# Reordering of gate sums and scatters, value-phase PSUM banks, gate and weight load order, the low-part split of p, and an early Sqrt in the layer norms

A Trainium2 kernel in raw Bass, reviewed for correctness before it was run.

## The reference

~~~python
import math
import jax, jax.numpy as jnp
from jax import lax
import numpy as np
D_MODEL = 2048
BATCH = 1
SEQ = 512
DEPTH = 1
P_DIM = 256
CONV_CH = 1024
CONV_WIDTH = 31
ATTN_HEADS = 8
ATTN_HEAD_DIM = 64
ATTN_V_DIM = 2 * ATTN_HEAD_DIM
Q_BLOCK = 128
N_BRANCHES = 2
PEER_HEADS = 8
PEER_N_KEYS = 128
PEER_N_EXPERTS = PEER_N_KEYS * PEER_N_KEYS
PEER_KEY_DIM = 256
PEER_HALF = PEER_KEY_DIM // 2
PEER_TOPK = 16
TOKEN_BLOCK = 128
LN_EPS = 1e-5
ALPHA = (2.0 * DEPTH) ** 0.25
BETA = (8.0 * DEPTH) ** -0.25
COL_CONV = 2 * CONV_CH
COL_Q = ATTN_HEADS * 2 * ATTN_HEAD_DIM
COL_K = ATTN_HEADS * 2 * ATTN_HEAD_DIM
COL_V = ATTN_HEADS * ATTN_V_DIM
COL_GATE = N_BRANCHES * D_MODEL
IN_COLS = COL_CONV + COL_Q + COL_K + COL_V + COL_GATE
SPLITS = (COL_CONV, COL_CONV + COL_Q, COL_CONV + COL_Q + COL_K, COL_CONV + COL_Q + COL_K + COL_V)
kernel_name = "hybrid_conv_diffattn_peer_deepnorm"
def lambda_init(layer_idx):
    return 0.8 - 0.6 * math.exp(-0.3 * layer_idx)
def layer_norm(x, g, b):
    xf = x.astype(jnp.float32)
    mu = jnp.mean(xf, axis=-1, keepdims=True)
    var = jnp.mean(jnp.square(xf - mu), axis=-1, keepdims=True)
    return ((xf - mu) * lax.rsqrt(var + LN_EPS)).astype(x.dtype) * g + b
def rms_norm(x, g):
    xf = x.astype(jnp.float32)
    ms = jnp.mean(jnp.square(xf), axis=-1, keepdims=True)
    return (xf * lax.rsqrt(ms + LN_EPS)).astype(x.dtype) * g
def alibi_slopes():
    return jnp.asarray(2.0 ** (-8.0 * np.arange(1, ATTN_HEADS + 1) / ATTN_HEADS), dtype=jnp.float32)
def conformer_conv(a, dw_w, dw_b, ln_g, ln_b, w_pw):
    h = a[..., :CONV_CH] * jax.nn.sigmoid(a[..., CONV_CH:])
    h = lax.conv_general_dilated(
        h, dw_w.astype(h.dtype), window_strides=(1,), padding=[(CONV_WIDTH - 1, 0)],
        dimension_numbers=('NWC', 'WIO', 'NWC'), feature_group_count=CONV_CH) + dw_b
    h = layer_norm(h, ln_g, ln_b)
    h = jax.nn.silu(h)
    return h @ w_pw
def diff_attention(q, k, v, lam, lam_init, subln_g, w_o, slopes):
    B, S, _ = q.shape
    nb = S // Q_BLOCK
    scale = ATTN_HEAD_DIM ** -0.5
    qb = q.reshape(B, nb, Q_BLOCK, ATTN_HEADS, 2, ATTN_HEAD_DIM).transpose(1, 0, 3, 4, 2, 5)
    kh = k.reshape(B, S, ATTN_HEADS, 2, ATTN_HEAD_DIM).transpose(0, 2, 3, 1, 4)
    vh = v.reshape(B, S, ATTN_HEADS, ATTN_V_DIM).transpose(0, 2, 1, 3)
    kpos = jnp.arange(S)
    def block(args):
        qblk, bi = args
        s = jnp.einsum('bhmqd,bhmkd->bhmqk', qblk, kh).astype(jnp.float32) * scale
        qpos = bi * Q_BLOCK + jnp.arange(Q_BLOCK)
        dist = qpos[:, None] - kpos[None, :]
        bias = -slopes[:, None, None] * dist.astype(jnp.float32)[None]
        s = jnp.where((dist >= 0)[None, None, None], s + bias[None, :, None], -jnp.inf)
        pr = jax.nn.softmax(s, axis=-1)
        a = pr[:, :, 0] - lam * pr[:, :, 1]
        return jnp.einsum('bhqk,bhkv->bhqv', a.astype(vh.dtype), vh)
    o = lax.map(block, (qb, jnp.arange(nb)))
    o = o.transpose(1, 0, 3, 2, 4).reshape(B, S, ATTN_HEADS, ATTN_V_DIM)
    o = rms_norm(o, subln_g) * (1.0 - lam_init)
    return o.reshape(B, S, ATTN_HEADS * ATTN_V_DIM) @ w_o
def peer(x, w_q, sub_keys, u_tab, v_tab):
    B, S, D = x.shape
    xt = x.reshape((B * S) // TOKEN_BLOCK, TOKEN_BLOCK, D)
    def block(xb):
        q = (xb @ w_q).reshape(TOKEN_BLOCK, PEER_HEADS, 2, PEER_HALF)
        s = jnp.einsum('thcd,hcnd->thcn', q, sub_keys).astype(jnp.float32)
        vals, idx = lax.top_k(s, PEER_TOPK)
        cand = vals[:, :, 0, :, None] + vals[:, :, 1, None, :]
        cand_ids = idx[:, :, 0, :, None] * PEER_N_KEYS + idx[:, :, 1, None, :]
        best, pos = lax.top_k(cand.reshape(TOKEN_BLOCK, PEER_HEADS, PEER_TOPK * PEER_TOPK), PEER_TOPK)
        ids = jnp.take_along_axis(cand_ids.reshape(TOKEN_BLOCK, PEER_HEADS, PEER_TOPK * PEER_TOPK), pos, axis=-1)
        g = jax.nn.softmax(best, axis=-1)
        u = u_tab[ids]
        v = v_tab[ids]
        h = jax.nn.gelu(jnp.einsum('td,thkd->thk', xb, u))
        w = (g * h.astype(jnp.float32)).astype(xb.dtype)
        return jnp.einsum('thk,thkd->td', w, v)
    return lax.map(block, xt).reshape(B, S, D)
def setup_inputs(seed: int = 0) -> dict:
    key = jax.random.key(seed)
    ks = jax.random.split(key, 32)
    f32 = jnp.float32
    L, D = DEPTH, D_MODEL
    def nrm(k, shape, scale):
        return jax.random.normal(k, shape, f32) * scale
    w_in = jnp.concatenate([
        nrm(ks[2], (L, D, COL_CONV), D ** -0.5),
        nrm(ks[3], (L, D, COL_Q + COL_K), D ** -0.5),
        nrm(ks[4], (L, D, COL_V), BETA * D ** -0.5),
        nrm(ks[5], (L, D, COL_GATE), D ** -0.5),
    ], axis=-1)
    return {
        "x": nrm(ks[0], (BATCH, SEQ, D), 1.0),
        "p": nrm(ks[1], (DEPTH, BATCH, SEQ, P_DIM), 1.0),
        "w_in": w_in,
        "b_gate": nrm(ks[6], (L, COL_GATE), 0.02),
        "conv_dw_w": nrm(ks[7], (L, CONV_WIDTH, 1, CONV_CH), CONV_WIDTH ** -0.5),
        "conv_dw_b": nrm(ks[8], (L, CONV_CH), 0.02),
        "conv_ln_g": 1.0 + nrm(ks[9], (L, CONV_CH), 0.02),
        "conv_ln_b": nrm(ks[10], (L, CONV_CH), 0.02),
        "conv_w_out": nrm(ks[11], (L, CONV_CH, D), BETA * CONV_CH ** -0.5),
        "attn_lambda_q1": nrm(ks[12], (L, ATTN_HEAD_DIM), 0.1),
        "attn_lambda_k1": nrm(ks[13], (L, ATTN_HEAD_DIM), 0.1),
        "attn_lambda_q2": nrm(ks[14], (L, ATTN_HEAD_DIM), 0.1),
        "attn_lambda_k2": nrm(ks[15], (L, ATTN_HEAD_DIM), 0.1),
        "attn_subln_g": 1.0 + nrm(ks[16], (L, ATTN_V_DIM), 0.02),
        "attn_w_o": nrm(ks[17], (L, COL_V, D), BETA * COL_V ** -0.5),
        "w_out": nrm(ks[18], (L, D, D), BETA * D ** -0.5),
        "ln1_g": 1.0 + nrm(ks[19], (L, D), 0.02),
        "ln1_b": nrm(ks[20], (L, D), 0.02),
        "peer_w_q": nrm(ks[21], (L, D, PEER_HEADS * PEER_KEY_DIM), D ** -0.5),
        "peer_sub_keys": nrm(ks[22], (L, PEER_HEADS, 2, PEER_N_KEYS, PEER_HALF), PEER_HALF ** -0.5),
        "peer_u": nrm(ks[23], (L, PEER_N_EXPERTS, D), D ** -0.5),
        "peer_v": nrm(ks[24], (L, PEER_N_EXPERTS, D), BETA),
        "ln2_g": 1.0 + nrm(ks[25], (L, D), 0.02),
        "ln2_b": nrm(ks[26], (L, D), 0.02),
        "ple_w_proj": nrm(ks[27], (L, P_DIM, D), BETA * P_DIM ** -0.5),
        "ple_w_gate": nrm(ks[28], (L, D, D), D ** -0.5),
        "ple_b_gate": nrm(ks[29], (L, D), 0.02),
    }
def reference(x, p, w_in, b_gate, conv_dw_w, conv_dw_b, conv_ln_g, conv_ln_b, conv_w_out,
              attn_lambda_q1, attn_lambda_k1, attn_lambda_q2, attn_lambda_k2, attn_subln_g, attn_w_o,
              w_out, ln1_g, ln1_b, peer_w_q, peer_sub_keys, peer_u, peer_v, ln2_g, ln2_b,
              ple_w_proj, ple_w_gate, ple_b_gate):
    B, S, D = x.shape
    slopes = alibi_slopes()
    for i in range(DEPTH):
        lam_init = lambda_init(i)
        proj = x @ w_in[i]
        a_conv, q, k, v, g_logits = jnp.split(proj, SPLITS, axis=-1)
        y_conv = conformer_conv(a_conv, conv_dw_w[i], conv_dw_b[i], conv_ln_g[i], conv_ln_b[i], conv_w_out[i])
        lam = (jnp.exp(jnp.sum(attn_lambda_q1[i] * attn_lambda_k1[i]).astype(jnp.float32))
               - jnp.exp(jnp.sum(attn_lambda_q2[i] * attn_lambda_k2[i]).astype(jnp.float32)) + lam_init)
        y_attn = diff_attention(q, k, v, lam, lam_init, attn_subln_g[i], attn_w_o[i], slopes)
        gates = jax.nn.sigmoid(g_logits + b_gate[i]).reshape(B, S, N_BRANCHES, D)
        mixed = gates[:, :, 0] * y_conv + gates[:, :, 1] * y_attn
        x = layer_norm(ALPHA * x + mixed @ w_out[i], ln1_g[i], ln1_b[i])
        x = layer_norm(ALPHA * x + peer(x, peer_w_q[i], peer_sub_keys[i], peer_u[i], peer_v[i]), ln2_g[i], ln2_b[i])
        e = p[i] @ ple_w_proj[i]
        x = x + jax.nn.sigmoid(x @ ple_w_gate[i] + ple_b_gate[i]) * e
    return x
_drawn_inputs = setup_inputs
def setup_inputs(seed=0):
    import zlib
    import numpy as np
    out = dict(_drawn_inputs(seed))
    spreads = {}
    factors = {'b_gate': 5.839,
     'conv_dw_b': 3.31,
     'conv_ln_g': 4.55,
     'conv_ln_b': 5.011,
     'attn_lambda_q2': 6.65,
     'attn_subln_g': 3.994,
     'ln2_g': 2.843,
     'ln2_b': 3.023,
     'ple_b_gate': 8.0}
    for name, (base, spread) in spreads.items():
        noise = np.random.default_rng([zlib.crc32(name.encode()), seed]).standard_normal(out[name].shape)
        drawn = base * np.exp(spread * noise) if base else spread * noise
        out[name] = __import__('jax').numpy.asarray(drawn.astype(out[name].dtype))
    for name, factor in factors.items():
        out[name] = (out[name] * factor).astype(out[name].dtype)
    return out
~~~

## The kernel before

This version passed the check below.

Parts that the change does not touch are left out, as marked.

~~~python
from contextlib import ExitStack
import concourse.bass as bass
from concourse import mybir
P = 128
F32 = mybir.dt.float32
F32R = mybir.dt.float32r
U32 = mybir.dt.uint32
ALU = mybir.AluOpType
ACT = mybir.ActivationFunctionType
AX = mybir.AxisListType
D = 2048
T = 512
TT = T // P
KD = D // P
CH = 1024
NH = 8
W = 31
NK = 128
TOPK = 16
PH = 8
ALPHA = 2.0 ** 0.25
LAM0 = 0.2
EPS = 1e-5
# ... lines 24 to 27 left out
U4 = 2 * PH
U5 = 128
U6 = 128
U7 = 2
# ... lines 32 to 37 left out
B5 = B4 + 2 * U4
B6 = B5 + 2 * U5
B7 = B6 + 2 * U6
B8 = B7 + 2 * U7
NB = B8 + 2 * U8
NU = NB // 2
AHEAD = 4
FIRST_GATE_TAIL = 3 * NH
TD = T - P
NX = 32
TU = TD - NX
NJ = P // NX
NP = PH * TOPK
NRT = 6
PRE = 10
POST = PRE + 8 * NRT
RING = 4
NXP = NP // NJ
NUP = NXP + NP
NTG = 24
TILE_DOTS = [j % 4 != 3 for j in range(32)]
POST_DOTS = [j % 5 != 4 and j < 20 for j in range(4 * (64 - POST))]
assert sum(TILE_DOTS) == NTG and NTG * NRT + sum(POST_DOTS) == NUP and NTG % RING == 0
assert NTG < NXP <= 2 * NTG
PUTS = 3 * NP
PUT_ROW = [6 + 154 * j // PUTS for j in range(PUTS)]
SUM_BLOCKS = 204
LEAD = 2
DVE_LO = B5 + 4 * PRE
C_BIAS, C_LNG, C_LNB, C_SLOPE, NCPAR = W, W + 1, W + 2, W + 3, W + 5
V_LN1G, V_LN1B, V_LN2G, V_LN2B, V_PLEB, V_BG, V_SUB = 0, 16, 32, 48, 64, 80, 112
NPV = 113
def build(nc, ws, xT, pT, cpar, pvec, lamT, keysT, u_tab, v_tab, out):
    out2 = out.rearrange("b t d -> (b t) d")
    gate_sp = nc.dram_tensor("gate_spill", (2 * KD, P, T), F32).ap()
    eg_sp = nc.dram_tensor("expert_spill", (NK, P, 2, TD), F32).ap()
    eg_flat = eg_sp.rearrange("k p c (t o) -> (k p c t) o", o=1)
    with ExitStack() as ctx:
        def sem(name):
            return ctx.enter_context(nc.semaphore(name))
        KB = 1024
        base = 16512
        size = 212832 - 64
        ctx.enter_context(nc.sbuf_tensor("arena", [P, size // 4], F32))
        def at(name, offset, shape, dt=F32):
            n = 4
            for s in shape[1:]:
                n *= s
            assert offset + n <= size, (name, offset + n, size)
            return nc.alloc_sbuf_tensor_at(name, shape, dt, offset=base + offset)
        o_raw, o_whi, o_wlo, o_ahi, o_alo, o_r, o_s, o_c = [
            k * KB for k in (0, 16, 32, 48, 80, 112, 144, 176)]
        raw = at("raw", o_raw, [P, 2, 2, 1024])
        whi = at("whi", o_whi, [P, 4, 1024], F32R)
        wlo = at("wlo", o_wlo, [P, 4, 1024], F32R)
        ahi = at("ahi", o_ahi, [P, KD, T], F32R)
        alo = at("alo", o_alo, [P, KD, T], F32R)
# ... lines 95 to 106 left out
        yacc = at("yacc", o_s + 24 * KB, [P, D])
        phi = at("phi", o_ahi + 24 * KB, [P, 2, T], F32R)
        plo = at("plo", o_ahi + 28 * KB, [P, 2, T], F32R)
        eT = at("eT", o_s, [P, KD, T])
        c = [o_c]
# ... lines 112 to 162 left out
        sq = small("sq", [P, 2, T])
        std = small("std", [P, T])
        rstd = small("rstd", [P, T])
        nrm = small("nrm", [P, 2, T])
        assert c[0] <= o_after_ln
        c[0] = o_after_ln
        gl = small("gl", [P, 2, 2, T])
        mt = small("mt", [P, T])
        xr = small("xr", [P, 2, T])
        msum = small("msum", [P, T])
        assert c[0] <= size
        keys = at("keys", o_after_ln, [P, 2 * PH, NK])
        c[0] = o_phase
        s4 = small("s4", [P, TT, NK])
        s4b = small("s4b", [P, TT, NK])
        cand = small("cand", [P, TT, TOPK * TOPK])
        assert c[0] <= o_after_ln
        c[0] = o_after_ln + 8 * KB
        qs = small("qs", [P, 2, T])
        assert c[0] <= size
        c[0] = o_s
        top = small("top", [P, 2, TT, TOPK])
# ... lines 185 to 200 left out
        gsum = small("gsum", [P, TT * PH])
        grcp = small("grcp", [P, TT * PH])
        assert c[0] <= o_c
        c[0] = o_phase
        gd = small("gd", [P, NP])
        idf = small("idf", [P, NP])
        idx = small("idx", [P, NP], U32)
        hd = small("hd", [P, NP])
        xg = small("xg", [P, 2, NXP])
        hx = small("hx", [P, NXP])
        goff = small("goff", [P, TD // P, NP], U32)
        gval = small("gval", [P, TD // P, NP])
        o_route = c[0]
        gflat = small("gflat", [P, TD // P, NP])
        gone = small("gone", [P, TD // P, NP])
        same = small("same", [P, 2, NP])
        xsrc = small("xsrc", [P, 2, NP])
        c[0] = o_route
        hg = small("hg", [P, 2, 2, 2, TD])
        wt = small("wt", [P, TD])
        o_route_end = c[0]
        c[0] = max(c[0], o_after_ln + 8 * KB)
        hst = small("hst", [P, 2, TD])
        msum2 = at("msum2", c[0] - 3 * KB, [P, T])
        o_p = c[0]
        assert c[0] <= size
        c[0] = o_p
        pin = small("pin", [P, 2, T])
        assert c[0] <= size
        c[0] = o_after_ln
        sig = small("sig", [P, 2, T])
        yT = small("yT", [P, 2, T])
        yn = small("yn", [P, 2, TT, P])
        assert c[0] <= size
        ps = [ctx.enter_context(nc.psum_tensor(f"bank{i}", [P, T], F32)) for i in range(4)]
        quad = ctx.enter_context(nc.psum_tensor("quad", [P, D], F32))
        ps += [quad[:, i * T:(i + 1) * T] for i in range(4)]
        ps_s, ps_t, ps_x, ps_o = ps[2:4], ps[4:6], ps[6], ps[7]
        raw_in = [sem("raw_in0"), sem("raw_in1")]
        hi_done = sem("hi_done")
# ... lines 241 to 316 left out
        def _(sp):
# ... lines 318 to 370 left out
            def expert_loads(first, n):
                with sp.Fori(0, n) as i:
                    for s in range(2):
                        load_unit(2 * i + first + (B4 // 2 + s), s)
            def load_hg(k, s):
                k2 = sp.snap(k * 2)
                sp.dma_start(hg[:, s], eg_sp[bass.ds(k2, 2)].rearrange("k p c t -> p k c t")
                             ).then_inc(hg_in[s], 16)
            expert_loads(0, U4 // 2 + POST)
            for k in range(2 * (64 - POST)):
                load_unit(B5 // 2 + 2 * POST + k, k % 2)
                if k == 2:
                    sp.dma_start(pin[:], pT).then_inc(p_in, 16)
                if k == 6:
                    for a in range(TD // P):
                        sp.wait_ge(put[a], 16 * NP)
                    for s in range(2):
                        sp.wait_ge(gelu_out[s], 16 * 4)
                    for s in range(2):
                        load_hg(s, s)
                if k in (9, 10):
                    sp.wait_ge(w_ok, 2 * (k - 7) - 2)
                    load_hg(k - 7, k - 9)
            def group_loads(g, first=False, hg_pairs=4):
                for k in range(8):
                    if first and k in (0, 2):
                        for s in range(2):
                            sp.wait_ge(gelu_out[s], 16 * (6 if k == 0 else U5 // 2))
                    if first and k == 0:
                        for pair in range(2):
                            sp.wait_ge(w_ok, 6 + 2 * pair)
                            load_hg(4 + pair, pair)
                    load_unit(g * 8 + (B6 // 2 + k), k % 2)
                    if k % 2 == 1 and k // 2 < hg_pairs:
                        sp.wait_ge(w_ok, g * 8 + (8 + k + 1))
                        load_hg(sp.snap(g * 4 + (6 + k // 2)), k // 2 % 2)
            group_loads(0, first=True)
            with sp.Fori(1, 14) as g:
                group_loads(g)
            group_loads(14, hg_pairs=2)
            for k in range(8):
                load_unit(B6 // 2 + 15 * 8 + k, k % 2)
            with sp.Fori(0, (U7 + U8) // 2 - 1) as i:
                for s in range(2):
                    load_unit(2 * i + (B7 // 2 + s), s)
            for s in range(2):
                sp.wait_ge(out_done[s], 16 * KD // 2)
        @block.gpsimd
        def _(pool):
            nc.gpsimd.memset(ones[:], 1.0)
            nc.gpsimd.memset(eps[:], EPS)
            nc.gpsimd.memset(zero[:], 0.0)
            nc.gpsimd.iota(gcol[:], [[P, TD // P]], base=TD, channel_multiplier=1,
# ... lines 424 to 428 left out
            nc.gpsimd.iota(nd[:], [[1, T]], base=-(T - P), channel_multiplier=-1,
                           allow_small_or_imprecise_dtypes=True)
            pool.drain()
            nc.gpsimd.affine_select(out=ident[:], in_=ident[:], compare_op=ALU.not_equal, fill=1.0,
                                    base=0, pattern=[[-1, P]], channel_multiplier=1)
            nc.gpsimd.affine_select(out=nd[:], in_=nd[:], compare_op=ALU.is_ge, fill=-1e30,
                                    base=T - P, pattern=[[-1, T]], channel_multiplier=1)
            pool.drain().then_inc(const_ok, 1)
            def lo_part(b, s):
                pool.wait_ge(hi_done, b + 1)
                nc.gpsimd.tensor_tensor(wlo[:, s], raw[:, s // 2, s % 2], whi[:, s].bitcast(F32),
                                        ALU.subtract).then_inc(lo_done, 1)
            def lo_parts(first, n):
                with pool.Fori(0, n // 4) as i:
                    for s in range(4):
                        lo_part(4 * i + (first + s), s)
            def spread_picks():
                pool.wait_ge(xsrc_ok, 1)
                for j in range(NJ):
                    pool.dma_start(xg[j * NX:(j + 1) * NX], xsrc[P - NX:P, :, j * NXP:(j + 1) * NXP]
                                   ).then_inc(xg_in, 16)
            def put_gate(a, n):
                if n == 0:
                    pool.wait_ge(offs_ok, 1)
                    pool.wait_ge(zero_out, 16 * NK // 4)
                pool.wait_ge(sum_ok, (n // TOPK * 2 + a) * TOPK + n % TOPK + 1 if a < 2 else 2 * NP + n + 1)
                if n % TOPK == 0 and n:
                    pool.wait_ge(put[a], 16 * n)
                nc.gpsimd.indirect_dma_start(
                    eg_flat, bass.IndirectOffsetOnAxis(ap=goff[:, a, n:n + 1], axis=0),
                    gval[:, a, n:n + 1], None).then_inc(put[a], 16)
            def extra_gates():
                pool.wait_ge(hx_w, 1)
                for j in range(NJ):
                    pool.dma_start(gone[P - NX:P, TU // P, j * NXP:(j + 1) * NXP],
                                   hx[j * NX:(j + 1) * NX]).then_inc(xw_in, 16)
            def put_gates(n):
                if n == 3 * NTG + RING:
                    extra_gates()
                for j in range(PUTS):
                    if PUT_ROW[j] == n:
                        if j < 2 * NP:
                            put_gate(j // TOPK % 2, j // (2 * TOPK) * TOPK + j % TOPK)
                        else:
                            put_gate(TU // P, j - 2 * NP)
            def gather_u():
                for n in range(NUP):
                    if n >= RING:
                        pool.wait_ge(rows_used, n - RING + 1)
                    at_col = xg[:, 0, n:n + 1].bitcast(U32) if n < NXP else idx[:, n - NXP:n - NXP + 1]
                    nc.gpsimd.indirect_dma_start(
                        urows[:, n % RING], None, u_tab,
                        bass.IndirectOffsetOnAxis(ap=at_col, axis=0)).then_inc(rows_in[n % RING], 16)
                    put_gates(n)
            def gather_v():
                pool.wait_ge(blk_done, B6)
                for n in range(NP):
                    if n >= RING:
                        pool.wait_ge(rows_used, NUP + n - RING + 1)
                    nc.gpsimd.indirect_dma_start(
                        vrows[:, n % RING], None, v_tab,
                        bass.IndirectOffsetOnAxis(ap=idx[:, n:n + 1], axis=0)).then_inc(rows_in[n % RING], 16)
            lo_parts(0, DVE_LO)
            spread_picks()
            pool.wait_ge(offs_ok, 1)
            pool.wait_ge(xg_in, 16 * NJ)
            gather_u()
            gather_v()
            pool.wait_ge(lo_done, B7)
            lo_parts(B7, NB - B7)
        @block.tensor
        def _(pe):
            def three(ps_out, hi, lo, xh, xl, first, last):
                pe.matmul(ps_out, hi, xh, start=first, stop=False)
                pe.matmul(ps_out, hi, xl, start=False, stop=False)
                return pe.matmul(ps_out, lo, xh, start=False, stop=last)
            def one_block(b, s, bank, half, wait_x=None, n=T):
                pe.wait_ge(lo_done, b + 1)
                for k in range(8):
                    kk = 8 * half + k
                    if wait_x is not None:
                        pe.wait_ge(wait_x, kk + 1)
                    t = slice(k * P, (k + 1) * P)
                    mm = three(ps[bank][:, 0:n], whi[:, s, t], wlo[:, s, t], ahi[:, kk, 0:n],
                               alo[:, kk, 0:n], kk == 0, kk == KD - 1)
                mm.then_inc(blk_done, 1)
# ... lines 515 to 517 left out
            def first_units(b, wait_x):
                for half in range(2):
                    pe.wait_ge(lo_done, b + half + 3)
                    for k in range(8):
                        pe.wait_ge(wait_x, 8 * half + k + 1)
                        t, kk = slice(k * P, (k + 1) * P), 8 * half + k
                        for u in range(2):
                            mm = three(ps[u][:], whi[:, 2 * u + half, t], wlo[:, 2 * u + half, t],
# ... lines 526 to 574 left out
            def head(h, first=False):
                for n in range(16):
                    if n % 2 == 0:
                        pe.wait_ge(evac1, 8 * h + n // 2 + 1)
                    one_block(16 * h + n, n % 4, n // 2 % 2, n % 2,
                              wait_x=x_pair if first and n < 2 else None)
                    if n == 4:
                        scores(h, 0)
# ... lines 583 to 618 left out
            def branch_unit(j, s, wait_x=False):
                for half, (xh, xl) in enumerate(((swhi, swlo), (oThi, oTlo))):
                    pe.wait_ge(lo_done, 2 * j + (B2 + half + 1))
                    for k in range(8):
                        if wait_x and half == 0:
                            pe.wait_ge(ln[0]["lo_ok"], k + 1)
                        t = slice(k * P, (k + 1) * P)
# ... lines 626 to 636 left out
            def out_unit(j, s, first=False):
                if not first:
                    pe.wait_ge(res_ok, j - 1)
                for half in range(2):
                    one_block(2 * j + (B3 + half), 2 * s + half, s, half,
                              wait_x=mix_ok if first and s == 0 else None)
            pe.wait_ge(evac2, U2)
            out_unit(0, 0, first=True)
# ... lines 645 to 656 left out
            def query_pair(i, second=False):
                for s in range(2):
                    for half in range(2):
                        one_block(4 * i + (B4 + 2 * s + half), 2 * s + half, s, half)
                        if second and s == 0 and half == 0:
                            pe.wait_ge(sc_free, 1)
                            key_scores(0, 0)
                        if half == 0:
                            pe.wait_ge(sc_free, 2 * i + s)
                            key_scores(2 * i + (s - 1), 1 - s)
# ... lines 667 to 673 left out
            def expert_step(i):
                for s in range(2):
                    pe.wait_ge(evac5, i * 2 + (s + 1))
                    for half in range(2):
                        one_block(i * 4 + (B5 + 2 * s + half), 2 * s + half, s, half, n=TU)
            pe.wait_ge(evac4, U4)
            pe.wait_ge(sc_free, U4)
# ... lines 681 to 683 left out
            for k in range(KD):
                mm = pe.transpose(quad[:, k * P:(k + 1) * P], x1e[:, k, TD:T], ident[:])
            mm.then_inc(x1e_full, 1)
            expert_step(1)
            pe.wait_ge(x1e_ok, 2)
            for k in range(KD):
                mm = pe.transpose(quad[:, k * P:(k + 1) * P], res[:, k, TD:T], ident[:])
            mm.then_inc(x1t_full, 1)
            with pe.Fori(2, 64) as i:
                expert_step(i)
            def value_group(g, q):
                for u in range(8):
                    pe.wait_ge(evac6, g * 8 + (u + 1))
                    for half in range(2):
                        b, s = g * 16 + (B6 + 2 * u + half), 2 * (u % 2) + half
                        pe.wait_ge(lo_done, b + 1)
                        for k in range(8):
                            if u == 0 and half == 0:
                                pe.wait_ge(w_ok, g * 8 + (k + 1))
                            t = slice(k * P, (k + 1) * P)
                            mm = three(ps[s][:, 0:TD], whi[:, s, t], wlo[:, s, t],
                                       xwhi[q][:, k], xwlo[q][:, k], k == 0, k == 7)
                        mm.then_inc(blk_done, 1)
            pe.wait_ge(evac5, 2 + U5)
            with pe.Fori(0, 8) as i:
                for q in range(2):
                    value_group(2 * i + q, q)
            def project(n, first_bank, after=None):
                pe.wait_ge(lo_done, B7 + n + 1)
                for j in range(4):
                    if n == 1:
                        pe.wait_ge(yacc_used, j + 1)
                    for k in range(2):
                        t = slice((2 * j + k) * P, (2 * j + k + 1) * P)
                        mm = three(ps[first_bank + j][:], whi[:, n, t], wlo[:, n, t],
                                   phi[:, k], plo[:, k], k == 0, k == 1)
                    if j == 1 and after is not None:
                        after()
                mm.then_inc(blk_done, 1)
# ... lines 723 to 725 left out
            pe.wait_ge(evac6, 2 + U6)
            pe.wait_ge(p_ok, 1)
            project(0, 0)
            pe.wait_ge(yacc_ok, 1)
            for q in range(4):
                for k in range(4):
                    d = slice((4 * q + k) * P, (4 * q + k + 1) * P)
                    mm = pe.transpose(ps[4 + q][:, k * P:(k + 1) * P], yacc[:, d], ident[:])
            mm.then_inc(yacc_full, 1)
            project(1, 4)
# ... lines 736 to 746 left out
            def ple_pair(i, second=False):
                for s in range(2):
                    pe.wait_ge(evac8, 2 * i + (s - 1))
                    for half in range(2):
                        one_block(4 * i + (B8 + 2 * s + half), 2 * s + half, s, half)
                        if second and s == 0:
                            turn_y(half, half)
                        elif half == 0:
                            turn_y(2 * i + (s - 1), 1 - s)
            first_units(B8, ln[2]["lo_ok"])
            pe.wait_ge(evac7, KD)
            ple_pair(1, second=True)
            with pe.Fori(2, U8 // 2) as i:
                ple_pair(i)
            turn_y(U8 - 1, 1)
        @block.scalar
        def _(act):
            def hi_part(b, s, unit=None):
                nxt = b + AHEAD
                act.wait_ge(blk_done, b + 1)
                act.wait_ge(raw_in[s // 2], unit)
                act.activation(whi[:, s], raw[:, s // 2, s % 2], ACT.Copy).then_inc(hi_done, 1)
            def step(b, s):
                hi_part(b, s, (b - s) * 4 + 32)
            def norm_squares(i, n, src):
                for k in range(n):
                    act.wait_ge(ln[i]["cent"], k + 1)
                    if k >= 2:
                        act.wait_ge(ln[i]["sqr_used"], k - 1)
                    act.activation(sq[:, k % 2], src[:, k], ACT.Square).then_inc(ln[i]["sqr"], 1)
                act.wait_ge(ln[i]["sqr_used"], n)
                act.activation(std[:], ps_o[:], ACT.Sqrt, bias=eps[:], scale=1.0 / (n * P)
                               ).then_inc(ln[i]["std_ok"], 1)
            def norm_affine(i, n, dst, hi, func, gain, bias, between=None):
                for k in range(n):
                    if between is not None:
                        between(k)
                    act.wait_ge(ln[i]["scaled"], k + 1)
                    act.activation(dst[:, k], nrm[:, k % 2], func, bias=bias(k), scale=gain(k)
                                   ).then_inc(ln[i]["affine"], 1)
                    act.drain()
                    act.activation(hi[:, k], dst[:, k], ACT.Copy).then_inc(ln[i]["hi_ok"], 1)
            act.sem_inc(evac1, 2)
            act.sem_inc(evac5, 2)
            act.sem_inc(yn_ok, 2)
            act.wait_ge(lam_sum, 1)
            act.activation(lame[:], ps_x[:, 0:2], ACT.Exp).then_inc(lam_exp, 1)
            for s in range(4):
# ... lines 795 to 799 left out
                act.wait_ge(raw_in[s // 2], 16)
                act.activation(whi[:, s], raw[:, s // 2, s % 2], ACT.Copy).then_inc(hi_done, 1)
            act.wait_ge(setup_ok, 1)
            def softmax_exp(h, b):
# ... lines 804 to 809 left out
            def take_aT(h, b):
                act.wait_ge(t_full, 4 * h + b + 1)
                n = (b + 1) * P
                act.copy(aT[:, b % 2, 0:n], ps_t[b % 2][:, 0:n]).then_inc(aT_ok, 1)
            def take_gate(g, bank, slot):
                act.activation(gout[:, slot], ps[bank][:], ACT.Sigmoid, bias=pv[:, bass.ds(g + V_BG, 1)]
                               ).then_inc(evac1, 1)
                act.drain()
# ... lines 818 to 823 left out
            def head(h, first=False):
                for n in range(16):
# ... lines 826 to 828 left out
                    if n == 1:
                        act.mul(qT[:], ps[0][:], 0.125).then_inc(evac1, 1)
                    if n == 3:
                        act.copy(kT[:], ps[1][:]).then_inc(evac1, 1)
                    if n == 5:
                        act.copy(vT[:], ps[0][:]).then_inc(evac1, 1)
                        softmax_exp(h, 0)
                    if n == 6:
                        act.wait_ge(vtr_full, h + 1)
                        act.copy(vn[:].rearrange("p a b -> p (a b)"), ps_o[:]).then_inc(vn_ok, 1)
                    if n == 7:
                        act.copy(glu[:, W - 1:], ps[1][:]).then_inc(evac1, 1)
                        softmax_exp(h, 1)
                    if n == 8:
                        take_aT(h, 0)
                    if n == 9:
                        act.activation(sg[:], ps[0][:], ACT.Sigmoid).then_inc(evac1, 1)
                        act.drain().then_inc(sg_ok, 1)
                        softmax_exp(h, 2)
# ... lines 848 to 896 left out
            with act.Fori(0, PH) as i:
                for s in range(4):
                    step(4 * i + (B4 + s), s)
                    if s % 2 == 1:
                        act.copy(qs[:, s // 2], ps[s // 2][:]).then_inc(evac4, 1)
            def expert_step(i, first=False):
                for s in range(4):
                    step(i * 4 + (B5 + s), s)
                    if s % 2 == 1:
# ... lines 906 to 908 left out
                        else:
                            act.activation(hst[:, u, TU:TD], ones[:, 0:NX], ACT.Copy)
                        act.activation(hst[:, u, 0:TU], ps[u][:, 0:TU], ACT.Gelu_apprx_tanh).then_inc(evac5, 1)
                        act.drain()
                        act.dma_start(eg_sp[i * 2 + u, :, 0], hst[:, u]).then_inc(gelu_out[u], 16)
            act.copy(x1e[:, :, TD:T].rearrange("p k (j t) -> p k j t", j=NJ),
                     res[:, :, TU:TD].unsqueeze(2).broadcast_to((P, KD, NJ, NX))).then_inc(x1e_ok, 1)
            expert_step(0, first=True)
            act.wait_ge(x1e_full, 1)
# ... lines 918 to 933 left out
            def take_e(n, first_bank):
                for j in range(4):
                    act.copy(eT[:, 4 * n + j], ps[first_bank + j][:]).then_inc(evac7, 1)
            for n in range(3):
                step(B7 + n, n)
# ... lines 939 to 972 left out
        def _(dve):
# ... lines 974 to 1071 left out
            with dve.Fori(0, U2 // 2) as i:
                for s in range(2):
                    dve.wait_ge(gl_in[s], 32 * i + 32)
                    dve.wait_ge(blk_done, 4 * i + (B2 + 2 * s + 2))
                    dve.tensor_tensor(gl[:, s, 0], gl[:, s, 0], ps[2 * s][:], ALU.mult)
                    dve.tensor_tensor(gl[:, s, 1], gl[:, s, 1], ps[2 * s + 1][:], ALU.mult).then_inc(evac2, 1)
                    dve.drain()
                    dve.tensor_tensor(mt[:], gl[:, s, 0], gl[:, s, 1], ALU.add)
# ... lines 1080 to 1082 left out
                    dve.tensor_tensor(alo[:, 2 * i + s], mt[:], ahi[:, 2 * i + s].bitcast(F32),
                                      ALU.subtract).then_inc(mix_ok, 1)
            def residual_pair(i, first=False):
                for s in range(2):
# ... lines 1087 to 1171 left out
            dve.drain()
            mine = TU // P
            assert TU % P == P - NX
            dve.scalar_tensor_tensor(idf[:], i1n[:, mine].rearrange("p h k -> p (h k)"), float(NK),
                                     i2n[:, mine].rearrange("p h k -> p (h k)"), ALU.mult, ALU.add)
# ... lines 1177 to 1180 left out
            dense = slice(0, TD // P)
            dve.scalar_tensor_tensor(gflat[:].rearrange("p a n -> p (a n)"),
                                     i2n[:, dense].rearrange("p a h k -> p (a h k)"), float(NK),
                                     i1n[:, dense].rearrange("p a h k -> p (a h k)"), ALU.mult, ALU.add)
            dve.tensor_copy(gone[:].rearrange("p a n -> p (a n)"),
                            gn[:, dense].rearrange("p a h k -> p (a h k)"))
            dve.drain()
            for a in range(TD // P):
                dve.tensor_scalar(gflat[:, a], gflat[:, a], 2.0 * TD, gcol[:, a:a + 1], ALU.mult, ALU.add)
            dve.drain()
            dve.tensor_copy(goff[:].rearrange("p a n -> p (a n)"), gflat[:].rearrange("p a n -> p (a n)"))
            dve.drain().then_inc(offs_ok, 1)
            dve.wait_ge(xg_in, 16 * NJ)
            def lo_part(b, s):
                dve.wait_ge(hi_done, b + 1)
                dve.tensor_tensor(wlo[:, s], raw[:, s // 2, s % 2], whi[:, s].bitcast(F32),
                                  ALU.subtract).then_inc(lo_done, 1)
            def dot(n, m, s):
                dve.wait_ge(rows_in[s], 16 * m + 16)
                dve.scalar_tensor_tensor(urows[:, s], urows[:, s], 1.0, quad[:], ALU.mult, ALU.mult,
                                         accum_out=hd[:, bass.ds(n, 1)]).then_inc(rows_used, 1)
            def extra_dot(n):
                dve.wait_ge(rows_in[n % RING], 16 * (n // RING) + 16)
                rows = urows[:, n % RING].rearrange("p (k d) -> p k d", k=KD)
                dve.scalar_tensor_tensor(rows, rows, 1.0, x1e[:, :, TD:T], ALU.mult, ALU.mult,
                                         accum_out=hx[:, n:n + 1]).then_inc(rows_used, 1)
                if n == NXP - 1:
                    dve.drain().then_inc(hx_ok, 1)
            def sum_gate(j):
                if j < 2 * NP:
                    a, n = j // TOPK % 2, j // (2 * TOPK) * TOPK + j % TOPK
                else:
                    a, n = TU // P, j - 2 * NP
                if j == 2 * NP:
                    dve.wait_ge(xw_in, 16 * NJ)
                here = slice(0, n // TOPK * TOPK + TOPK)
                dve.scalar_tensor_tensor(same[:, j % 2, here], gflat[:, a, here], gflat[:, a, n:n + 1], gone[:, a, here],
                                         ALU.is_equal, ALU.mult, accum_out=gval[:, a, n:n + 1]
                                         ).then_inc(sum_ok, 1)
            def sum_gates(block):
                dve.drain()
                for j in range(PUTS * block // SUM_BLOCKS, min(PUTS, PUTS * (block + 1) // SUM_BLOCKS)):
                    sum_gate(j)
            def expert_tile(t, extra=False):
                n = 0
                def next_dot():
                    nonlocal n
                    if extra and NTG * t + n < NXP:
                        extra_dot(NTG * t + n)
                    else:
                        dot(NTG * t + (n - NXP), NTG // RING * t + n // RING, n % RING)
                    n += 1
# ... lines 1233 to 1258 left out
            def expert_weights(g, k, q):
# ... lines 1260 to 1265 left out
                dve.drain()
                dve.tensor_tensor(xwlo[q][:, k], wt[:], xwhi[q][:, k].bitcast(F32), ALU.subtract
                                  ).then_inc(w_ok, 1)
            def add_rows(n, m, s, first=False):
                dve.drain()
                dve.wait_ge(rows_in[s], 16 * m + (16 + 16 * NUP // RING))
                w = hd[:, bass.ds(n, 1)]
                if first:
                    dve.tensor_scalar(yacc[:], vrows[:, s], w, None, ALU.mult).then_inc(rows_used, 1)
                else:
                    dve.scalar_tensor_tensor(yacc[:], vrows[:, s], w, yacc[:], ALU.mult, ALU.add
                                             ).then_inc(rows_used, 1)
            for k in range(8):
                expert_weights(0, k, 0)
                if k >= 5:
                    lo_part(B6 + k - 5, k - 5)
            lo_part(B6 + 3, 3)
            dve.wait_ge(blk_done, B6)
            dve.wait_ge(p_in, 16)
            dve.tensor_copy(phi[:], pin[:])
            dve.drain()
            dve.tensor_tensor(plo[:], pin[:], phi[:].bitcast(F32), ALU.subtract).then_inc(p_ok, 1)
            dve.wait_ge(hd_gelu, 1)
            dve.tensor_tensor(hd[:], hd[:], gd[:], ALU.mult)
            def add_values(g, q, first=False, last=False):
                for u in range(8):
                    ahead = not last or u < 6
                    if not last:
                        if u == 0:
                            expert_weights(g + 1, 0, 1 - q)
                        if u < 7:
                            expert_weights(g + 1, u + 1, 1 - q)
                    if ahead:
                        lo_part(g * 16 + (B6 + 2 * u + 4), 2 * u % 4)
                    dve.wait_ge(blk_done, g * 16 + (B6 + 2 * u + 2))
                    for n in range(2):
                        r = res[:, 2 * u + n, 0:TD]
                        p = ps[2 * (u % 2) + n][:, 0:TD]
                        if first:
                            ad = dve.scalar_tensor_tensor(r, r, ALPHA, p, ALU.mult, ALU.add)
                        else:
                            ad = dve.tensor_tensor(r, r, p, ALU.add)
                    ad.then_inc(evac6, 1)
                    if last:
                        for n in range(2):
                            dve.drain()
                            if u == 0 and n == 0:
                                dve.tensor_copy(msum2[:, 0:TD], res[:, 0, 0:TD])
                            else:
                                dve.tensor_tensor(msum2[:, 0:TD], msum2[:, 0:TD], res[:, 2 * u + n, 0:TD], ALU.add)
                    if first:
                        for n in range(max(0, 2 * (u - 3)), 2 * (u - 2) if 3 <= u < 7 else 0):
                            add_rows(n, n // RING, n % RING, first=(n == 0))
                    else:
                        add_rows(8 * g + u, 2 * g + u // RING, u % RING)
                    if ahead:
                        lo_part(g * 16 + (B6 + 2 * u + 5), (2 * u + 1) % 4)
            add_values(0, 0, first=True)
            add_values(1, 1)
            with dve.Fori(1, 7) as i:
                for q in range(2):
                    add_values(2 * i + q, q)
            add_values(14, 0)
            add_values(15, 1, last=True)
            dve.drain().then_inc(yacc_ok, 1)
            dve.wait_ge(yacc_full, 1)
            for q in range(4):
                r = res[:, 4 * q:4 * q + 4, TD:T]
                ya = dve.scalar_tensor_tensor(r, r, ALPHA, ps[4 + q][:].rearrange("p (k t) -> p k t", k=4),
                                              ALU.mult, ALU.add)
                ya.then_inc(yacc_used, 1)
            dve.drain()
            dve.tensor_reduce(msum2[:, TD:T], res[:, :, TD:T].rearrange("p k t -> p t k"), AX.X, ALU.add)
            def after_ln2(k):
                dve.tensor_tensor(alo[:, k], res[:, k], ahi[:, k].bitcast(F32), ALU.subtract
                                  ).then_inc(ln[2]["lo_ok"], 1)
            norm(2, KD, res, after_ln2)
# ... lines 1343 to 1348 left out
def kernel(**inputs):
# ... lines 1350 to 1390 left out
    args = [nc.dram_tensor(n, x.shape, F32, kind="ExternalInput").ap() for n, x in arrays.items()]
    args.append(nc.dram_tensor("y", (1, T, D), F32, kind="ExternalOutput").ap())
# ... lines 1393 to 1396 left out
~~~

## The change

The change shortens the hand-over from the expert phase to the value phase. The 384 gate sums and scatters finish inside the dot tiles, in an explicit `PUT_ORDER` that mixes the first heads of the third token tile with the last heads of the other two. Value groups begin on PSUM banks 2 and 3, so the tensor engine need not wait for the last GELU evacuation. Weight loads go ahead of the gated-activation loads, the split of `p` moves into the first value group, and each layer norm issues a one-column Sqrt early so that the table load is hidden.

~~~diff
--- before.py
+++ after.py
@@ -59,10 +59,15 @@
 POST_DOTS = [j % 5 != 4 and j < 20 for j in range(4 * (64 - POST))]
 assert sum(TILE_DOTS) == NTG and NTG * NRT + sum(POST_DOTS) == NUP and NTG % RING == 0
 assert NTG < NXP <= 2 * NTG
 PUTS = 3 * NP
-PUT_ROW = [6 + 154 * j // PUTS for j in range(PUTS)]
-SUM_BLOCKS = 204
+PUT_ROW = [6 + 140 * j // PUTS for j in range(PUTS)]
+SUM_BLOCKS = 184
+PUT_HEADS = [(a, h) for h in range(7) for a in (0, 1)]
+PUT_HEADS += [(2, 0), (0, 7), (2, 1), (1, 7)] + [(2, h) for h in range(2, 8)]
+PUT_ORDER = [(a, h * TOPK + k) for a, h in PUT_HEADS for k in range(TOPK)]
+assert sorted(PUT_ORDER) == [(a, n) for a in range(TD // P) for n in range(NP)]
+FIRST_EXTRA = PUT_ORDER.index((2, 0))
 LEAD = 2
 DVE_LO = B5 + 4 * PRE
 C_BIAS, C_LNG, C_LNB, C_SLOPE, NCPAR = W, W + 1, W + 2, W + 3, W + 5
 V_LN1G, V_LN1B, V_LN2G, V_LN2B, V_PLEB, V_BG, V_SUB = 0, 16, 32, 48, 64, 80, 112
@@ -212,9 +217,9 @@
         gval = small("gval", [P, TD // P, NP])
         o_route = c[0]
         gflat = small("gflat", [P, TD // P, NP])
         gone = small("gone", [P, TD // P, NP])
-        same = small("same", [P, 2, NP])
+        same = small("same", [P, 3, NP])
         xsrc = small("xsrc", [P, 2, NP])
         c[0] = o_route
         hg = small("hg", [P, 2, 2, 2, TD])
         wt = small("wt", [P, TD])
@@ -387,21 +392,20 @@
                     for s in range(2):
                         sp.wait_ge(gelu_out[s], 16 * 4)
                     for s in range(2):
                         load_hg(s, s)
-                if k in (9, 10):
-                    sp.wait_ge(w_ok, 2 * (k - 7) - 2)
-                    load_hg(k - 7, k - 9)
+                if k in (10, 11):
+                    sp.wait_ge(w_ok, 2 * (k - 8) - 2)
+                    load_hg(k - 8, k - 10)
             def group_loads(g, first=False, hg_pairs=4):
                 for k in range(8):
                     if first and k in (0, 2):
                         for s in range(2):
                             sp.wait_ge(gelu_out[s], 16 * (6 if k == 0 else U5 // 2))
-                    if first and k == 0:
-                        for pair in range(2):
-                            sp.wait_ge(w_ok, 6 + 2 * pair)
-                            load_hg(4 + pair, pair)
                     load_unit(g * 8 + (B6 // 2 + k), k % 2)
+                    if first and k < 2:
+                        sp.wait_ge(w_ok, 6 + 2 * k)
+                        load_hg(4 + k, k)
                     if k % 2 == 1 and k // 2 < hg_pairs:
                         sp.wait_ge(w_ok, g * 8 + (8 + k + 1))
                         load_hg(sp.snap(g * 4 + (6 + k // 2)), k // 2 % 2)
             group_loads(0, first=True)
@@ -450,9 +454,9 @@
             def put_gate(a, n):
                 if n == 0:
                     pool.wait_ge(offs_ok, 1)
                     pool.wait_ge(zero_out, 16 * NK // 4)
-                pool.wait_ge(sum_ok, (n // TOPK * 2 + a) * TOPK + n % TOPK + 1 if a < 2 else 2 * NP + n + 1)
+                pool.wait_ge(sum_ok, PUT_ORDER.index((a, n)) + 1)
                 if n % TOPK == 0 and n:
                     pool.wait_ge(put[a], 16 * n)
                 nc.gpsimd.indirect_dma_start(
                     eg_flat, bass.IndirectOffsetOnAxis(ap=goff[:, a, n:n + 1], axis=0),
@@ -466,12 +470,9 @@
                 if n == 3 * NTG + RING:
                     extra_gates()
                 for j in range(PUTS):
                     if PUT_ROW[j] == n:
-                        if j < 2 * NP:
-                            put_gate(j // TOPK % 2, j // (2 * TOPK) * TOPK + j % TOPK)
-                        else:
-                            put_gate(TU // P, j - 2 * NP)
+                        put_gate(*PUT_ORDER[j])
             def gather_u():
                 for n in range(NUP):
                     if n >= RING:
                         pool.wait_ge(rows_used, n - RING + 1)
@@ -695,17 +696,19 @@
                 for u in range(8):
                     pe.wait_ge(evac6, g * 8 + (u + 1))
                     for half in range(2):
                         b, s = g * 16 + (B6 + 2 * u + half), 2 * (u % 2) + half
+                        bank = 2 * ((u + 1) % 2) + half
+                        if u == 1 and half == 0:
+                            pe.wait_ge(evac5, 2 + U5)
                         pe.wait_ge(lo_done, b + 1)
                         for k in range(8):
                             if u == 0 and half == 0:
                                 pe.wait_ge(w_ok, g * 8 + (k + 1))
                             t = slice(k * P, (k + 1) * P)
-                            mm = three(ps[s][:, 0:TD], whi[:, s, t], wlo[:, s, t],
+                            mm = three(ps[bank][:, 0:TD], whi[:, s, t], wlo[:, s, t],
                                        xwhi[q][:, k], xwlo[q][:, k], k == 0, k == 7)
                         mm.then_inc(blk_done, 1)
-            pe.wait_ge(evac5, 2 + U5)
             with pe.Fori(0, 8) as i:
                 for q in range(2):
                     value_group(2 * i + q, q)
             def project(n, first_bank, after=None):
@@ -768,8 +771,9 @@
                 act.activation(whi[:, s], raw[:, s // 2, s % 2], ACT.Copy).then_inc(hi_done, 1)
             def step(b, s):
                 hi_part(b, s, (b - s) * 4 + 32)
             def norm_squares(i, n, src):
+                act.activation(std[:, 0:1], eps[:], ACT.Sqrt)
                 for k in range(n):
                     act.wait_ge(ln[i]["cent"], k + 1)
                     if k >= 2:
                         act.wait_ge(ln[i]["sqr_used"], k - 1)
@@ -1206,16 +1210,13 @@
                                          accum_out=hx[:, n:n + 1]).then_inc(rows_used, 1)
                 if n == NXP - 1:
                     dve.drain().then_inc(hx_ok, 1)
             def sum_gate(j):
-                if j < 2 * NP:
-                    a, n = j // TOPK % 2, j // (2 * TOPK) * TOPK + j % TOPK
-                else:
-                    a, n = TU // P, j - 2 * NP
-                if j == 2 * NP:
+                a, n = PUT_ORDER[j]
+                if j == FIRST_EXTRA:
                     dve.wait_ge(xw_in, 16 * NJ)
                 here = slice(0, n // TOPK * TOPK + TOPK)
-                dve.scalar_tensor_tensor(same[:, j % 2, here], gflat[:, a, here], gflat[:, a, n:n + 1], gone[:, a, here],
+                dve.scalar_tensor_tensor(same[:, j % 3, here], gflat[:, a, here], gflat[:, a, n:n + 1], gone[:, a, here],
                                          ALU.is_equal, ALU.mult, accum_out=gval[:, a, n:n + 1]
                                          ).then_inc(sum_ok, 1)
             def sum_gates(block):
                 dve.drain()
@@ -1280,12 +1281,8 @@
                 if k >= 5:
                     lo_part(B6 + k - 5, k - 5)
             lo_part(B6 + 3, 3)
             dve.wait_ge(blk_done, B6)
-            dve.wait_ge(p_in, 16)
-            dve.tensor_copy(phi[:], pin[:])
-            dve.drain()
-            dve.tensor_tensor(plo[:], pin[:], phi[:].bitcast(F32), ALU.subtract).then_inc(p_ok, 1)
             dve.wait_ge(hd_gelu, 1)
             dve.tensor_tensor(hd[:], hd[:], gd[:], ALU.mult)
             def add_values(g, q, first=False, last=False):
                 for u in range(8):
@@ -1299,9 +1296,9 @@
                         lo_part(g * 16 + (B6 + 2 * u + 4), 2 * u % 4)
                     dve.wait_ge(blk_done, g * 16 + (B6 + 2 * u + 2))
                     for n in range(2):
                         r = res[:, 2 * u + n, 0:TD]
-                        p = ps[2 * (u % 2) + n][:, 0:TD]
+                        p = ps[2 * ((u + 1) % 2) + n][:, 0:TD]
                         if first:
                             ad = dve.scalar_tensor_tensor(r, r, ALPHA, p, ALU.mult, ALU.add)
                         else:
                             ad = dve.tensor_tensor(r, r, p, ALU.add)
@@ -1312,8 +1309,13 @@
                             if u == 0 and n == 0:
                                 dve.tensor_copy(msum2[:, 0:TD], res[:, 0, 0:TD])
                             else:
                                 dve.tensor_tensor(msum2[:, 0:TD], msum2[:, 0:TD], res[:, 2 * u + n, 0:TD], ALU.add)
+                    if first and u == 7:
+                        dve.wait_ge(p_in, 16)
+                        dve.tensor_copy(phi[:], pin[:])
+                        dve.drain()
+                        dve.tensor_tensor(plo[:], pin[:], phi[:].bitcast(F32), ALU.subtract).then_inc(p_ok, 1)
                     if first:
                         for n in range(max(0, 2 * (u - 3)), 2 * (u - 2) if 3 <= u < 7 else 0):
                             add_rows(n, n // RING, n % RING, first=(n == 0))
                     else:
~~~

## The check

The check is the build for the chip, then a run in the instruction-level simulator with its race detector on. The run must end, and the outputs must be finite and agree with the reference within bounds. The ways it can end:

A. it passes
B. a data race: two accesses to the same memory (SBUF, PSUM or DRAM) that nothing orders, a PSUM bank conflict among them
C. a semaphore race: a wait that different increments can meet, or an increment or clear that is not ordered with a wait and can change what the wait sees
D. deadlock or hang: instructions wait on each other for ever, whether the build finds the cycle, the simulator stops, or the run times out
E. NaN or inf turns up in an output or on the way
F. wrong values: finite, but they differ from the reference by more than the check allows
G. a read of memory that was never written or still holds another tile's data, or an access out of bounds
H. the build refuses the kernel: no space, an operand or instruction that the hardware rules do not allow, or a check of the builder such as low-precision accumulation
I. the chip stops the program with an error

## The review, before the run

**Gate sums against scatters (deadlock).** `put_gates(n)` runs after gather n, so dot n+1 needs every put of row n issued.
- Sum j falls near block 184·j/384. At 24 dots per 32 blocks that is about 0.36·j dots. Its put sits at row 6 + 140·j//384, so the old margin of about six rows remains.
- The last sum falls in block 183, after about 138 dots, and the last put is at row 145 of 160. Later blocks have empty ranges.

**Extra gates.** `FIRST_EXTRA` is 14·16 = 224.
- That is block 107, tile 3 step 11, with about 81 dots done.
- Pool reaches `extra_gates()` at gather 76, which needs `rows_used` ≥ 73. Puts up to that row need only sums below 195.
- `hx_w` must already precede dot 77, or the old version would have hung, so the wait on `xw_in` is satisfiable. Put (2, 0) comes later, at row 87.

**Scatter order.** For each token tile the heads still rise, and `pool.wait_ge(put[a], 16 * n)` orders them. A later head therefore overwrites with the larger sum. The `sum_ok` target equals the position in `PUT_ORDER`, which is also the DVE order.

**`same`.** 384/184 gives two or three sums per block, and `sum_gates` drains first. Three slots remove a write-after-write within a block. The 512 added bytes end at `o_route` + 5632, inside the 6144-byte `hg` slot 0, which is loaded only after all puts.

**Load order.** The Fori of `(U7 + U8) // 2 - 1` pairs at the end shows that `load_unit(u)` fetches unit u+2.
- At k = 9 the last expert-phase unit is issued, so waiting for `w_ok` 2 and 4 after k = 10 and 11 starves no `lo_part`.
- In group 0, `load_unit(0)` and `load_unit(1)` need low parts up to B6+3. DVE produces those with `hg` 0 to 3 only.
- `hg` 4 and 5 still wait for `w_ok` 6 and 8, so slot reuse is unchanged.
- `hg` 6 still waits for `w_ok` 10, which DVE reaches only after `hd_gelu`.

**Banks.** PE and DVE both use `2 * ((u + 1) % 2)` plus half or n.
- Expert blocks use banks 0 and 1, and `quad` uses 4 to 7. Banks 2 and 3 were released before the value phase.
- u = 1 is the first use of banks 0 and 1, and it waits for `evac5` ≥ 130.
- `evac6` ≥ 8g+u+1, with two initial credits, still frees the pair from u−2, also across groups.

**Split of p.** `pin` lies above `hst`, and nothing visible in the value phase writes it. `phi` and `plo` are written after `blk_done` ≥ B6 and read after `p_ok`. The `hd` product is still drained by `add_rows` before use.

**Early Sqrt (least trusted).** `act.activation(std[:, 0:1], eps[:], ACT.Sqrt)` writes `std` before any wait on `cent`, and `std` shares the phase arena.
- The later full write of `std` is ordered through `sqr` and `sqr_used`. The previous norm's read of `std` is ordered through `scaled`.
- Norm 2: with the norm buffers starting at or near `o_phase`, the four bytes sit about 4096 in. That is inside `gval` (3968 to 5504), whose scatters ended long before.
- Norm 1: the branch and output buffers lie after `o_after_ln`.
- Norm 0 is the open one. Those bytes may belong to an attention or convolution buffer whose last DVE read act has not waited for, and that layout is not shown. The gate tail after the heads gives act waits on later PE blocks, which cover PE reads but not necessarily a late convolution read.

**Build and numerics.** The `[P, 1]` operands match, other calls also omit bias, and the arithmetic is unchanged.

A 77%, B 13%, C 1%, D 4%, E 1%, F 2%, G 1%, H 1%, I 0%.

Forecast: A.

## The result

The version passed the check. It also gave the right result on a Trainium2 chip.

## An earlier try

An earlier version of this change deadlocked:

~~~text
DeadlockException: Deadlock detected!
simulate(): machine quiescent with 45 timeline(s) still parked — deadlock:
  core 0 I-10273: parked on SemWait { wait: SyncWait { sync_type: semaphore, id: 202, ant_name: Some("xw_in"), wait_mode: sem_ge_imm, wait_value: Some(64), wait_reg: None }, receive_overhead_ns: 7 }
  core 0 I-10274: parked on DeviceAcquire { device: Engine { engine: DVE, component: WAIT_STAGE }, role: OTHER, parts: DeviceParts { mask: 65535, mode: 0 } }
  core 0 I-10276: parked on DeviceAcquire { device: Engine { engine: DVE, component: WAIT_STAGE }, role: OTHER, parts: DeviceParts { mask: 65535, mode: 0 } }
  core 0 I-10278: parked on DeviceAcquire { device: Engine { engine: DVE, component: WAIT_STAGE }, role: OTHER, parts: DeviceParts { mask: 65535, mode: 0 } }
  core 0 I-10279: parked on DeviceAcquire { device: Engine { engine: DVE, component: WAIT_STAGE }, role: OTHER, parts: DeviceParts { mask: 65535, mode: 0 } }
  core 0 I-12261: parked on SemWait { wait: SyncWait { sync_type: semaphore, id: 103, ant_name: Some("lo_done"), wait_mode: sem_ge_reg, wait_value: None, wait_reg: Some("SP_tmp_423") }, receive_overhead_ns: 0 }
[cut]
~~~

From that version to this one:

~~~diff
--- before.py
+++ after.py
@@ -56,20 +56,20 @@
 NUP = NXP + NP
 NTG = 24
 TILE_DOTS = [j % 4 != 3 for j in range(32)]
 POST_DOTS = [j % 5 != 4 and j < 20 for j in range(4 * (64 - POST))]
 assert sum(TILE_DOTS) == NTG and NTG * NRT + sum(POST_DOTS) == NUP and NTG % RING == 0
 assert NTG < NXP <= 2 * NTG
 PUTS = 3 * NP
 PUT_ROW = [6 + 140 * j // PUTS for j in range(PUTS)]
 SUM_BLOCKS = 184
-PUT_HEADS = [(a, h) for h in range(6) for a in (0, 1)]
-PUT_HEADS += [(2, 0), (0, 6), (2, 1), (1, 6), (2, 2), (0, 7), (2, 3), (1, 7), (2, 4), (2, 5), (2, 6), (2, 7)]
+PUT_HEADS = [(a, h) for h in range(7) for a in (0, 1)]
+PUT_HEADS += [(2, 0), (0, 7), (2, 1), (1, 7)] + [(2, h) for h in range(2, 8)]
 PUT_ORDER = [(a, h * TOPK + k) for a, h in PUT_HEADS for k in range(TOPK)]
 assert sorted(PUT_ORDER) == [(a, n) for a in range(TD // P) for n in range(NP)]
 FIRST_EXTRA = PUT_ORDER.index((2, 0))
 LEAD = 2
 DVE_LO = B5 + 4 * PRE
 C_BIAS, C_LNG, C_LNB, C_SLOPE, NCPAR = W, W + 1, W + 2, W + 3, W + 5
 V_LN1G, V_LN1B, V_LN2G, V_LN2B, V_PLEB, V_BG, V_SUB = 0, 16, 32, 48, 64, 80, 112
 NPV = 113
 def build(nc, ws, xT, pT, cpar, pvec, lamT, keysT, u_tab, v_tab, out):
~~~

## Which parts matter

Each of these was run through the same check:

- the change without its part at lines 391 to 404 (from `if k in (9, 10):`) of the kernel before: passed the check
- the change without its part at lines 454 to 473 (from `pool.wait_ge(sum_ok, (n // TOPK * 2 + a) * TOPK + n % TOPK + 1 if a < `) of the kernel before: read memory that it had not written, or went out of bounds ("RuntimeError: Attempt to read data for sbuf tensor gval_146 (id: 104) accessed memory that's potentially conflicting with /   - cand_118 (line 92, ")
- the change without its part at lines 1284 to 1316 (from `dve.wait_ge(p_in, 16)`) of the kernel before: failed with a data race ("PsumBankConflict: PSUM bank conflict (core 0): DVE READ(bank0) and the earlier PE WRITE(bank0) both use PSUM bank 0, partitions 0-31, and nothing orders them: the earlier instruction is PE instruction #12387 and engine DVE is only synchronized with PE instructions through #12363. Two engines may not access one 2048-byte PSUM bank within the same 32-partition quadrant at the same time, reads included and whether or not their bytes overlap (here partitions 0-127 on PE and 0-127 on DVE): the bank is one single-ported RAM per partition and the hardware does ")

## Why

**The sums, the scatters and `xw_in`.** This is the riskiest place, and the earlier try decides it. In the DVE's code order, `if j == FIRST_EXTRA:` followed by `dve.wait_ge(xw_in, 16 * NJ)` comes before all later dots. In Pool's code order, `extra_gates()`, which increments `xw_in`, comes after gather `3 * NTG + RING` = 76. That gather waits for `rows_used` ≥ 73.

In the earlier try two tiles had six heads each before (2, 0), so `FIRST_EXTRA` was 12·16 = 192. With `SUM_BLOCKS = 184` that sum falls in block 92. If block b is step b % 32 of tile b // 32 (the call lies in lines left out), 48 + 21 = 69 dots precede it, or 70 if that step's own dot comes first; both are short of 73.

The DVE therefore waited for Pool's `extra_gates()`. By that count Pool stood before gather 73 or 74, waiting for one more `rows_used` from the DVE; the printed part of the report does not show Pool's wait. The tool shows an instruction parked on `xw_in` with value 64, with later entries held at the DVE's wait stage. The parked `lo_done` wait fits as a consequence, since the DVE also makes low parts in this phase.

Now seven heads of each come first, so `FIRST_EXTRA` is 224, in block 107. By the same count 72 + 9 = 81 dots precede it, and gather 76 needs 73.

**Puts against sums.** The last sum is in block 183, after about 138 dots, and its put is at row 145. Puts that are moved earlier need their sums earlier too. With `SUM_BLOCKS` left at 204, the last sum would follow about 153 dots, while Pool held gather 146 back for it. That would deadlock (not run).

**One order on two engines.** The DVE takes `a, n = PUT_ORDER[j]`, and Pool waits for `PUT_ORDER.index((a, n)) + 1`. The run without the Pool part shows why they must agree. The old formula lets (0, 112) go at `sum_ok` ≥ 225, but the DVE now writes that column as sum 240, so the count no longer names the column. The tool reported a read of `gval` bytes conflicting with `cand`. `gval` starts 3968 bytes past `o_phase` and `cand` 4096 bytes past it, so column (0, 112) lies in old `cand` bytes. Within each token tile the heads still rise, and the wait on `put[a]` keeps a later head's writes after those of the earlier heads.

**PSUM banks.** PE writes `bank = 2 * ((u + 1) % 2) + half`, and the DVE reads `ps[2 * ((u + 1) % 2) + n]`. Group 0 starts on banks 2 and 3, away from the expert blocks' banks 0 and 1. The wait for `evac5` ≥ 2 + U5 moves to u = 1, the first use of those banks. Without the DVE part, the DVE read bank 0 after a `blk_done` count that covered banks 2 and 3, while PE could already write bank 0. The tool reported that PSUM conflict.

**The split of p.** It still follows `blk_done` ≥ B6 and `p_in`, and PE still waits for `p_ok` before `project`. The undone part that raced also restored its old place, but the report names only the bank.

**Load order.** The run with the old SP order passed, so this part is not needed to pass the check. The new order also passed: `load_hg(4 + k, k)` keeps its `w_ok` targets.

**`same` and the early Sqrt.** A block holds two or three sums after one drain, so three slots keep the writes of one block apart. Two slots were not run. The full version passed with the race detector on, so no unordered access to `std[:, 0:1]` was reported in that run. Which instruction orders it in norm 0 is not settled, because that layout is left out.

## On a chip

A simulator pass does not show how a chip behaves under its own timing; here a run on a Trainium2 chip also gave the right result. Whether the early Sqrt hides a table load is open, since no timing is shown; that such a switch costs about 2.7 µs rests on the Trainium skill's page "ScalarE: Activation LUTs".

## The review in hindsight

The forecast was right. The deciding step was the count in "Extra gates": `FIRST_EXTRA` = 224, block 107, "about 81 dots done", set against gather 76, "which needs `rows_used` ≥ 73". The same count applied to the earlier try gives 192, block 92 and 69 or 70 dots, which fits the reported deadlock. The argument that `hx_w` precedes dot 77 because the old version did not hang is also sound, as the dot order is unchanged.

The review matched the Pool order with the DVE order, and the PE banks with the DVE banks. Both runs with one side undone failed, so these were the right pairs to compare.

One weakness is ranking. It named the early Sqrt as least trusted because of a layout that is left out, and gave deadlock 4%. The place that failed in the earlier try, which the review does not mention, was the `xw_in` wait, whose margin is now about eight dots. The review had both numbers, 81 and 73, but did not state that margin or say how small a reordering would use it up.

## What to carry to other kernels

When work on one in-order engine is moved earlier, recount every wait inside it: find what the signalling engine must finish first, and check that this needs nothing later in the waiter's own code. When a semaphore count stands for a position in an order, check that the producer and the consumer use the same order, or the count can be met while the wanted column is still unwritten. A change of PSUM bank parity has to be made on the writer and the reader together, and a guard for each bank's former user has to stand at or before that bank's new first use.
